# A change to a kernel

A Trainium2 kernel in raw Bass. Each change is traced through the code before it is run; then its result is given, and at the end why.

## The inputs

From the reference program:

~~~python
D_MODEL = 1024
BATCH = 1
SEQ = 512
DEPTH = 1
DEC_BATCH = 8
DEC_SEQ = 16
PAST_LEN = 512
CHUNK = 64
D_CONV = 1024
CONV_W = 3
N_RET_HEADS = 4
RET_DK = 256
RET_DV = 512
D_RET_QK = N_RET_HEADS * RET_DK
D_RET_V = N_RET_HEADS * RET_DV
D_FF = 2816
ROPE_BASE = 10000.0
LN_EPS = 1e-5
GN_EPS = 1e-6
ALPHA = (2 * DEPTH) ** 0.25
BETA = (8 * DEPTH) ** -0.25
SPLITS = (D_CONV, D_CONV, D_CONV, D_RET_QK, D_RET_QK, D_RET_V, D_RET_V, D_MODEL, D_MODEL)
D_IN = sum(SPLITS)
kernel_name = "hybrid_shortconv_retention_macaron_deepnorm_step"
_drawn_inputs = setup_inputs
def setup_inputs(seed: int = 0) -> dict:
    key = jax.random.key(seed)
    ks = jax.random.split(key, 24)
    f32 = jnp.float32
    def nrm(k, shape, scale):
        return jax.random.normal(k, shape, f32) * scale
    def gain(k):
        return 1.0 + nrm(k, (DEPTH, D_MODEL), 0.02)
    def bias(k):
        return nrm(k, (DEPTH, D_MODEL), 0.02)
    col_scale = jnp.concatenate([
        jnp.full((n,), BETA if i in (2, 5) else 1.0, f32) for i, n in enumerate(SPLITS)])
    return {
        "x_prompt": nrm(ks[0], (BATCH, SEQ, D_MODEL), 1.0),
        "x_sample": nrm(ks[1], (DEC_BATCH, DEC_SEQ, D_MODEL), 1.0),
        "cache_conv": nrm(ks[2], (DEPTH, DEC_BATCH, CONV_W - 1, D_CONV), 1.0),
        "state_ret": nrm(ks[3], (DEPTH, DEC_BATCH, N_RET_HEADS, RET_DK, RET_DV), 1.0),
        "ln1_g": gain(ks[4]),
        "ln1_b": bias(ks[5]),
        "ffn1_w_up": nrm(ks[6], (DEPTH, D_MODEL, 2 * D_FF), D_MODEL ** -0.5),
        "ffn1_w_down": nrm(ks[7], (DEPTH, D_FF, D_MODEL), BETA * D_FF ** -0.5),
        "w_in": nrm(ks[8], (DEPTH, D_MODEL, D_IN), D_MODEL ** -0.5) * col_scale,
        "conv_w": nrm(ks[9], (DEPTH, CONV_W, D_CONV), CONV_W ** -0.5),
        "w_conv_br": nrm(ks[10], (DEPTH, D_CONV, D_MODEL), BETA * D_CONV ** -0.5),
        "w_ret_br": nrm(ks[11], (DEPTH, D_RET_V, D_MODEL), BETA * D_RET_V ** -0.5),
        "w_out": nrm(ks[12], (DEPTH, D_MODEL, D_MODEL), BETA * D_MODEL ** -0.5),
        "ln2_g": gain(ks[13]),
        "ln2_b": bias(ks[14]),
        "ffn2_w_up": nrm(ks[15], (DEPTH, D_MODEL, 2 * D_FF), D_MODEL ** -0.5),
        "ffn2_w_down": nrm(ks[16], (DEPTH, D_FF, D_MODEL), BETA * D_FF ** -0.5),
        "ln3_g": gain(ks[17]),
        "ln3_b": bias(ks[18]),
    }
def setup_inputs(seed=0):
    import zlib
    import numpy as np
    out = dict(_drawn_inputs(seed))
    spreads = {}
    factors = {'ln2_g': 2.717, 'ln2_b': 2.836, 'ln3_g': 2.875, 'ln3_b': 2.903}
    for name, (base, spread) in spreads.items():
        noise = np.random.default_rng([zlib.crc32(name.encode()), seed]).standard_normal(out[name].shape)
        drawn = base * np.exp(spread * noise) if base else spread * noise
        out[name] = __import__('jax').numpy.asarray(drawn.astype(out[name].dtype))
    for name, factor in factors.items():
        out[name] = (out[name] * factor).astype(out[name].dtype)
    return out
~~~

## The kernel

This version passes the check below. Parts that the changes do not touch are left out, as marked.

~~~python
from contextlib import ExitStack
import concourse.bass as bass
import numpy as np
from concourse import mybir
D = 1024
NP, NS_, TS = 512, 8, 16
NT = NP + NS_ * TS
TT = NT // 128
PT = NP // 128
HALF = NT // 2
KT = D // 128
D_FF = 2816
FT = D_FF // 128
PAIRS = 10
GROUPS = (2, 4, 4, 4, 4, 4)
H, DK, DV = 4, 256, 512
PAST_LEN = 512
ALPHA = 2.0 ** 0.25
# ... lines 19 to 26 stand in the diff
FFN_CHUNKS = 4 + FT
QUADS = 2 * PAIRS
NQRAW = 2
HEAD_CHUNKS = 12
# ... lines 31 to 59 left out
class Count:
    def __init__(self, at=0):
        self.at = at
    def __call__(self, more=0):
        return self.at + more
    def past(self, n):
        return self.at >= n
    def add(self, k=1):
        self.at += k
A11, S12, A12, S3, A22, S4 = range(6)
SLOT = {A11: 0, S12: 1, A12: 3, S3: 4, A22: 5, S4: 6}
def operand_order(stage):
    order = [(0, what) for what in range(6)]
    quads, group = QUAD_COUNT[stage], QUAD_GROUP[stage]
    for q in range(quads):
        starts, ends = q % group == 0, q % group == group - 1
        if starts and q + 1 < quads:
            order.append((q + 1, A11))
        if q + 1 < quads:
            order += [(q + 1, S12), (q + 1, A12), (q + 1, S3)]
            if not ends and q + 2 < quads:
                order.append((q + 2, A11))
# ... lines 82 to 84 left out
PLACE = [{item: n for n, item in enumerate(operand_order(stage))} for stage in range(3)]
P1, P6, P7, P4 = range(4)
def chain_order(stage):
    order = []
    quads, group = QUAD_COUNT[stage], QUAD_GROUP[stage]
    for q in range(quads):
        if q % group == 0:
            order.append((q, P1))
        order += [(q, P6), (q, P7)]
        if q % group != group - 1:
            order.append((q + 1, P1))
        order.append((q, P4))
    assert len(order) == len(set(order)) == 4 * quads
    return order
LINK = [{item: n for n, item in enumerate(chain_order(stage))} for stage in range(3)]
# ... lines 100 to 104 left out
    return local(n) + more >= QUAD_COUNT[stage_of(n)]
def chained(n, product):
    stage = stage_of(n)
    return 4 * QUAD_START[stage] + LINK[stage][local(n), product] + 1
# ... lines 109 to 114 stand in the diff
    f32, f32r = mybir.dt.float32, mybir.dt.float32r
    ALU, ACT = mybir.AluOpType, mybir.ActivationFunctionType
    ctx = ExitStack()
    with ctx:
        def sb(name, shape, dt=f32):
            return ctx.enter_context(nc.sbuf_tensor(name, shape, dt))
        def sem(name):
            return ctx.enter_context(nc.semaphore(name))
        z = sb("z", [128, TT, D])
        xh_at = (nc.sbuf_base + 31) // 32 * 32
        xh = sb("xh", [128, KT, NT], f32r)
        xl_at = (nc.sbuf_base + 31) // 32 * 32
        xl = sb("xl", [128, KT, NT], f32r)
# ... lines 128 to 133 left out
        mv = sb("mv", [128, TT + 1, 2])
# ... lines 135 to 167 left out
        xin = Region(h_at).take("xin", [128, KT, NT])
# ... lines 169 to 215 left out
        ps = ctx.enter_context(nc.psum_tensor("ps", [128, 8, 512], f32))
# ... lines 217 to 229 left out
        psum_full, psum_free = sem("psum_full"), sem("psum_free")
# ... lines 231 to 239 left out
        gate_r_in, mix_in = ([sem(f"{name}{i}") for i in range(KT // 2)] for name in ("gate_r_in", "mix_in"))
        merged_sum, merged_hi, merged_ready = sem("merged_sum"), sem("merged_hi"), sem("merged_ready")
        dve_step = sem("dve_step")
        act_done = sem("act_done")
# ... lines 244 to 250 stand in the diff
        packed = sem("packed")
        keys_masked = sem("keys_masked")
        conv_ready = sem("conv_ready")
        state_in = [sem(f"state_in{i}") for i in range(4)]
# ... lines 255 to 258 left out
        def cols(k, w, of):
            return of[:, k * w:(k + 1) * w]
# ... lines 261 to 274 left out
        def pair(b):
            return ps[:, b:b + 2, 0:HALF]
# ... lines 277 to 280 left out
        def gated_parts(n):
            dp, pt = (n // 2, n % 2) if n < 4 else (n - 4, None)
            dvs = slice(2 * dp, 2 * dp + 2)
            if n < 4:
                def part(t):
                    return t[:, dvs, 256 * pt:256 * pt + 256].rearrange("p k (t r) -> p t k r", t=2)
                tmp = ogt[:, 512 * pt:512 * pt + 512].rearrange("p (t k r) -> p t k r", t=2, k=2)
                return part(ogh), part(ogl), tmp, part(sg)
# ... lines 289 to 296 left out
        def _(sync):
            ck, qk = Count(), Count()
# ... lines 299 to 305 left out
            def load_quad(stage):
# ... lines 307 to 309 left out
                for part, what in ((0, S3), (1, A22)):
# ... lines 311 to 313 left out
                    sync.dma_start(qraw[:, slot, :], a["quads"][2 * n + part]).then_inc(quad_loaded[slot], 16)
                qk.add()
            def load_x(n):
                half, ks = X_PIECES[n]
                c, f = slice(half * HALF, (half + 1) * HALF), slice(ks[0], ks[-1] + 1)
                sync.dma_start(xin[:, f, c], a["x_T"][:, f, c]).then_inc(x_in[n], 16)
# ... lines 320 to 389 left out
            assert (ck.at, qk.at) == (CHUNKS, sum(QUAD_COUNT))
        @block.gpsimd
        def _(pool):
            ck, hk, qk = Count(FIRST_HI), Count(FIRST_HI), Count()
            def high(n):
                while hk.at < min(n, CHUNKS):
                    c = hk.at
                    if c >= NSPL:
                        pool.wait_ge(chunk_used, c - NSPL + 1)
                    pool.dma_start(wh[:, c % NSPL, :], a["weights"][c]).then_inc(hi_loaded[c % NSPL], 16)
                    hk.add()
            def low():
                c = ck.at
                high(c + 1)
                r = c % NSPL
                pool.wait_ge(raw_loaded[r], 16 * (c // NSPL + 1))
                pool.wait_ge(hi_loaded[r], 16 * (c // NSPL + 1 - len(range(r, FIRST_HI, NSPL))))
                pool.tensor_tensor(wl[:, r, :], raw[:, r, :], wh[:, r, :].bitcast(f32),
                                   ALU.subtract).then_inc(chunk_split, 1)
                ck.add()
            def sums(stage):
                n = qk.at
                if n == QUAD_START[stage] + QUAD_COUNT[stage]:
# ... lines 413 to 421 left out
                    pool.wait_ge(quad_ready, operand(n - 1, S3))
                pool.tensor_tensor(qs[:, 2, :], qraw[:, c0, 0:512], qraw[:, c0, 512:1024],
                                   ALU.add).then_inc(pool_sums, 1)
                qk.add()
# ... lines 426 to 431 stand in the diff
                sums(2 * k)
                if k == 1:
                    high(ck(2))
                    low()
                high(ck(2))
                low()
                low()
                sums(2 * k)
                for g in range(1, len(GROUPS)):
                    high(ck(3))
                    for _ in range(3):
                        sums(2 * k)
                        low()
                    sums(2 * k)
# ... lines 446 to 454 stand in the diff
                    low()
                for _ in range(len(PROJECTIONS) - 5):
                    sums(1)
            ffn(0)
            projections()
            for _ in range(KT - 1 + H * HEAD_CHUNKS + KT - 1):
                high(ck(2))
                low()
            low()
            ffn(1)
        @block.tensor
        def _(pe):
            ck, bk, hr, zr, hd, kc = (Count() for _ in range(6))
# ... lines 468 to 484 left out
            def chunk():
                s = ck.at % NSPL
                ck.add()
                if ck() > FIRST_HI:
                    pe.wait_ge(chunk_split, ck(-FIRST_HI))
                elif ck() > 1:
                    pe.wait_ge(first_low, ck(1))
                return s
            def idle_products(n, b):
                for _ in range(n):
                    mm(ps[:, b, 0:HALF], ones[:, 0:128], ones[:, :], True, True)
            def unit(w_of, x_hi, x_lo, kts, x_wait=None, skipped=0):
                b = bank(2)
                for half in range(2):
                    c = slice(half * HALF, (half + 1) * HALF)
                    for k in range(kts):
                        if x_wait:
                            x_wait(half, k)
# ... lines 503 to 513 stand in the diff
                        if half == 1:
                            last.then_inc(psum_full, 2)
                            owed[0] = chunk_each
            def unit_of_chunk(x_hi=xh, x_lo=xl, x_wait=None):
                s = chunk()
                unit(lambda k: (cols(k, 128, wh[:, s, :]), cols(k, 128, wl[:, s, :])), x_hi, x_lo, KT, x_wait)
                owed[0] = True
            def natural(n_chunks, l_hi, l_lo, before=None, ends_stage=False, led=None):
                b0 = bk.at - LEAD if led is not None else bk.at
                def product(s, k, t):
# ... lines 524 to 526 left out
                    last = mm3(ps[:, (b0 + t) % 8, :], (l_hi[:, k, tok], l_lo[:, k, tok]),
                               (cols(kk, 512, wh[:, s, :]), cols(kk, 512, wl[:, s, :])),
                               k == 0, k == 2 * n_chunks - 1)
                    if k == 2 * n_chunks - 1:
                        last.then_inc(psum_full, 1)
                for c in range(n_chunks - 3 * ends_stage):
                    leads = led is not None and c == 0
                    s = led if leads else chunk()
# ... lines 535 to 540 left out
                if ends_stage:
                    slots = []
                    for tiles in (range(EARLY), range(EARLY, TT)):
                        for n in range(3):
                            c = n_chunks - 3 + n
                            if tiles[0] == 0:
                                slots.append(chunk())
                                before(2 * c + 1)
                            for t in tiles:
                                for kk in range(2):
                                    product(slots[n], 2 * c + kk, t)
                            owed[0] = tiles[0] > 0
            def last_down(led, h0):
                b0 = bk.at - LEAD
                def product(s, half, k, t):
                    at = (t + 3 * half) if t < EARLY else 2 * EARLY + 2 * half + (t - EARLY)
# ... lines 557 to 559 left out
                    last = mm3(ps[:, (b0 + at) % 8, :], (hh[:, k, tok], hl[:, k, tok]),
                               (cols(kk, 512, wh[:, s, :]), cols(kk, 512, wl[:, s, :])), k == 0, k == 3)
                    if k == 3:
                        last.then_inc(psum_full, 1)
# ... lines 564 to 578 left out
            def first_down():
                slots, b0 = [], bk.at
                def product(n, t, k):
                    tok = slice(t * 128, (t + 1) * 128)
                    last = mm3(ps[:, (b0 + n * TT + t) % 8, :], (hh[:, k, tok], hl[:, k, tok]),
                               (cols(k, 512, wh[:, slots[n], :]), cols(k, 512, wl[:, slots[n], :])), k == 0, k == 1)
                    if k == 1:
                        last.then_inc(psum_full, 1)
# ... lines 587 to 611 left out
            def product(bank_at, slot, x, start):
                for k in range(4):
                    last = mm3(ps[:, bank_at, 0:HALF], (cols(k, 128, wqh[:, slot, :]), cols(k, 128, wql[:, slot, :])),
                               (x[0][:, k, :], x[1][:, k, :]), start and k == 0, k == 3, adds=not start)
                return last
            first_half, second_half = slice(0, HALF), slice(HALF, NT)
            b11 = xh[:, 0:4, first_half], xl[:, 0:4, first_half]
            b21 = xh[:, 4:8, first_half], xl[:, 4:8, first_half]
            b22 = xh[:, 4:8, second_half], xl[:, 4:8, second_half]
# ... lines 621 to 627 left out
            def quad(n):
# ... lines 629 to 645 left out
                elif stage_of(n) != 1:
# ... lines 647 to 659 left out
                    pe.wait_ge(first_low, k // 4 + 1)
            def ffn(first):
                if not first:
                    first_units()
# ... lines 664 to 672 stand in the diff
                    led = None
                    if g:
                        for q in range(4):
                            led = quad(n)
# ... lines 677 to 680 left out
                    elif g < len(GROUPS) - 1:
                        for half in range(2):
                            natural(tiles // 2, hh, hl, lambda k: pe.wait_ge(h_ready, h0 + k + 1),
                                    led=None if half else led)
                    else:
# ... lines 686 to 691 stand in the diff
                        b = bank()
                        if q == 0 and t == EARLY - 1:
                            idle_products(IDLE_TILE, b)
# ... lines 695 to 725 stand in the diff
                    last = nc.tensor.transpose(cols(k, 128, ps[:, b, :]), src, ident[:, :])
                    if owed[0]:
                        owed[0] = False
                        last.then_inc(chunk_used, 1)
                last.then_inc(psum_full, 1)
# ... lines 731 to 733 left out
            def state_products(group, slots):
                for bb in slots:
                    kc.add()
                    pe.wait_ge(keys_masked, kc())
                    for d in range(2):
                        b = bank()
                        last = mm(ps[:, b, :], km[:, bb, d * 128:(d + 1) * 128],
                                  vp[:, (4 * group + bb) // 2, :], True, True)
                    last.then_inc(psum_full, 2)
            def cross(group, i):
# ... lines 744 to 746 left out
                for d in range(2):
                    for bb in range(4):
                        s = 16 * (4 * group + bb)
                        mm(ps[32 * bb:32 * bb + 32, b, :], qx[:, d, s:s + 32], cols(d, DV, state[:, bb, :]),
                           d == 0, False)
                for bb in range(4):
                    s = SC0[4] + 16 * (4 * group + bb)
                    last = mm(ps[32 * bb:32 * bb + 32, b, :], sc[:, s:s + 32], vs[:, :], False, True)
                last.then_inc(psum_full, 1)
            def head(i):
                u0 = bk.at
                natural(4, xh, xl)
# ... lines 759 to 761 left out
                for j in range(TT):
# ... lines 763 to 766 left out
                    for d in range(2):
                        last = mm3(ps[:, b, at:at + n], (kh[:, d, kt], kl[:, d, kt]),
                                   (qh[:, d, q0:q0 + n], ql[:, d, q0:q0 + n]), d == 0, d == 1)
                    if j != 3:
                        last.then_inc(psum_full, 1)
                for _ in range(2):
# ... lines 773 to 776 left out
                for t in range(PT):
                    b = bank()
                    for j in range(t + 1):
                        c = SC0[j] + (t - j) * 128
                        last = mm3(ps[:, b, :], (sch[:, c:c + 128], scl[:, c:c + 128]),
                                   (vh[:, j, :], vl[:, j, :]), j == 0, j == t)
                    last.then_inc(psum_full, 1)
# ... lines 784 to 791 left out
                for dp in range(2):
                    for t in range(0, PT, 2):
                        transposed([cols(2 * dp + k, 128, on[:, 1 + t + n, :]) for n in range(2) for k in range(2)])
                for dp in range(2):
                    transposed([cols(2 * dp + k, 128, o) for k in range(2) for o in (on[:, 0, :], on5[:, :])])
                for d in range(2):
                    b = bank()
                    c = slice(d * 128, (d + 1) * 128)
                    for j in range(PT):
                        last = mm3(ps[:, b, :], (knh[:, j, c], knl[:, j, c]), (vh[:, j, :], vl[:, j, :]),
                                   j == 0, j == PT - 1)
                    last.then_inc(psum_full, 1)
                assert bk.at - u0 == U_OUT
                for m in range(4):
                    s = chunk()
                    w_ofs = [lambda k, u=u: (cols(2 * k + u, 128, wh[:, s, :]), cols(2 * k + u, 128, wl[:, s, :]))
                             for u in range(2)]
                    if m == 0:
                        bank(4)
                        by_halves(bk.at - 4, w_ofs, (ogh, ogl), 4, lambda half: head_wait())
                    else:
                        for w_of in w_ofs:
                            unit(w_of, ogh, ogl, 4, skipped=SKIPPED if m == 3 and w_of is w_ofs[1] else 0)
                    owed[0] = True
                    if m == 0:
                        state_products(1, (2, 3))
                bk.add(SKIPPED)
# ... lines 819 to 825 stand in the diff
                    quad(PROJ + q)
                for _ in range(2):
                    unit_of_chunk()
                unit_of_chunk(zh, zl, lambda half, k: pe.wait_ge(conv_ready, k + 1))
                for _ in range(KT - 1):
# ... lines 831 to 838 left out
            for half in range(2):
                natural(4, xh, xl, lambda k: pe.wait_ge(merged_ready, k + 1), ends_stage=half == 1)
            begin_stage()
            ffn(False)
            assert ck.at == CHUNKS
        @block.scalar
        def _(act):
            bk, root, ad, sn, hi = (Count() for _ in range(5))
            roles, merged = {}, {}
            def result(ins):
                ad.add()
                ins.then_inc(act_done, 1)
            def copy(out, in_, **kw):
                return nc.scalar.activation(out, in_, ACT.Copy, **kw)
            def full(n=1):
                b = bk.at % 8
                bk.add(n)
                act.wait_ge(psum_full, bk())
                return b
# ... lines 858 to 860 left out
            def quad_hi_part(n, what):
# ... lines 862 to 868 left out
                hi.add()
                assert hi.at == operand(n, what)
                copy(quad_slot(wqh, what), quad_source(n, what)).then_inc(quad_hi, 1)
            def chain_copy(n, product, out, **kw):
                act.wait_ge(chain_full, chained(n, product))
                copy(out, ps[:, roles[n][0], 0:HALF], **kw).then_inc(chain_copied, 1)
            def first_copy(n):
                chain_copy(n, P1, pu[:, n % 2, 0, :])
            def plain_hi(n):
                act.wait_ge(plain_summed, n + 1)
                result(copy(hh[:, n % 2, :], h32[:, :]))
            def x_hi_parts(stage):
                for j, t in enumerate((0, 2, 1, 3)):
                    act.wait_ge(t_summed, 4 * stage + j + 1)
                    copy(th[:, t, :], t32[:, t, :]).then_inc(t_hi, 1)
            def window(ffn):
# ... lines 885 to 888 left out
                b = full(2)
# ... lines 890 to 901 left out
            def gate(n):
# ... lines 903 to 914 left out
                else:
                    at = 2 * (m // 2 % 2)
                    act.wait_ge(h_summed, m // 2 + 1)
                    copy(by_tile(hh[:, at:at + 2, :]), c).then_inc(h_hi, 1)
            def quad(n):
# ... lines 920 to 932 left out
                chain_copy(n, P7, pu[:, n % 2, 2, :], scale=-1.0)
# ... lines 934 to 941 left out
                chain_copy(n, P4, c[:, 2, :], scale=-1.0)
                if prepares:
                    quad_hi_part(n + 1, A22)
                full(banks_of(n))
# ... lines 946 to 956 left out
            def roots(c0, c1):
                root.add()
                act.wait_ge(root_asked, root())
                result(nc.scalar.activation(rt[:, 1, c0:c1], rt[:, 0, c0:c1], ACT.Sqrt))
            def roots_and_to_T():
                for tiles in (range(EARLY), range(EARLY, TT)):
# ... lines 963 to 975 stand in the diff
                act.dma_start(xin[:, f, c], a["x_T"][:, f, c]).then_inc(x_in[n], 16)
            def first_hi_part(c, part=slice(0, D)):
                act.wait_ge(raw_loaded[c % NSPL], 16 * (c // NSPL + 1))
                copy(wh[:, c % NSPL, part], raw[:, c % NSPL, part]).then_inc(first_hi, 1)
            for n, (half, ks) in enumerate(X_PIECES):
                c, f = slice(half * HALF, (half + 1) * HALF), slice(ks[0], ks[-1] + 1)
                act.wait_ge(x_in[n], 16)
                result(copy(xh[:, f, c], xin[:, f, c]))
# ... lines 984 to 997 left out
            act.wait_ge(z_ready, TT)
# ... lines 999 to 1012 left out
            def unit_gate(out):
                b = full(2)
                nc.scalar.activation(two(out), pair(b), ACT.Sigmoid).then_inc(gate_made, 1)
            def projections():
# ... lines 1017 to 1028 left out
                for k in range(KT):
                    act.wait_ge(conv_made, k // 2 + 1)
                    copy(zh[:, k, :], yr[:, k, :]).then_inc(conv_hi, 1)
# ... lines 1032 to 1047 left out
            def merge_hi(ms):
                for m in ms:
                    act.wait_ge(merged_sum, m + 1)
                    copy(xh[:, m, :], yr[:, m, :]).then_inc(merged_hi, 1)
# ... lines 1052 to 1056 left out
            def masked_keys(group):
                for bb in range(4):
                    st = 4 * group + bb
                    copy(km[:, bb, :], kp[:, st // 2, :].bitcast(f32),
                         scale=odd_even[:, st % 2:st % 2 + 1]).then_inc(keys_masked, 1)
# ... lines 1062 to 1067 left out
            def head(i):
# ... lines 1069 to 1110 left out
                for n in range(6):
                    act.wait_ge(psum_free, bk(1))
                    hi, _, tmp, _ = gated_parts(n)
# ... lines 1114 to 1140 left out
            act.wait_ge(z_ready, 2 * TT)
# ... lines 1142 to 1144 left out
            roots(EARLY, TT)
            for t in range(TT):
                act.wait_ge(z_ready, 2 * TT + t + 1)
# ... lines 1148 to 1155 left out
        def _(dve):
            bk, ad, st, hr, zr, root, lo = (Count() for _ in range(7))
            V = nc.vector
# ... lines 1159 to 1163 left out
            def full(n=1):
                b = bk.at % 8
                bk.add(n)
                dve.wait_ge(psum_full, bk())
                return b
            def act_result(n=1):
                ad.add(n)
                dve.wait_ge(act_done, ad())
            def tt(out, x, y, op):
                return V.tensor_tensor(out, x, y, op)
            def split(hi, lo, x):
                step(V.tensor_copy(hi, x))
                after()
                return tt(lo, x, hi.bitcast(f32), ALU.subtract)
            def quad_lo_part(n, what):
# ... lines 1179 to 1181 left out
                tt(quad_slot(wql, what), quad_source(n, what), quad_slot(wqh, what).bitcast(f32),
                   ALU.subtract).then_inc(quad_ready, 1)
# ... lines 1184 to 1188 left out
            def fourth_sum(n):
                dve.wait_ge(dve_sums, 2 * n + 1)
                if n:
                    dve.wait_ge(quad_ready, operand(n - 1, S4))
# ... lines 1193 to 1199 stand in the diff
                t0 = 4 * stage
                tt(n1, b11, b12, ALU.subtract).then_inc(t_summed, 1)
                tt(t3, b22, b12, ALU.subtract).then_inc(t_summed, 1)
                dve.wait_ge(t_summed, t0 + 1)
                V.scalar_tensor_tensor(out=n2, in0=n1, scalar=-1.0, in1=b22, op0=ALU.mult,
                                       op1=ALU.subtract).then_inc(t_summed, 1)
                dve.wait_ge(t_summed, t0 + 3)
                V.scalar_tensor_tensor(out=t4, in0=n2, scalar=-1.0, in1=b21, op0=ALU.mult,
                                       op1=ALU.subtract).then_inc(t_summed, 1)
            def x_lo_parts(stage):
                dve.wait_ge(t_summed, 4 * stage + 4)
                for j, t in enumerate((0, 2, 1, 3)):
                    dve.wait_ge(t_hi, 4 * stage + j + 1)
                    tt(tl[:, t, :], t32[:, t, :], th[:, t, :].bitcast(f32), ALU.subtract).then_inc(t_ready, 1)
            def plain_tile(u):
                act_result()
                b = full(2)
# ... lines 1217 to 1219 left out
                b = full(2)
                tt(two(h32[:, :]), pair(b), s, ALU.mult).then_inc(psum_free, 2)
                dve.wait_ge(psum_free, bk())
                V.memset(mv[:, TT, 0:1], 0.0).then_inc(plain_summed, 1)
                act_result()
                tt(hl[:, u, :], h32[:, :], hh[:, u, :].bitcast(f32), ALU.subtract).then_inc(h_ready, 1)
            def h_lo_part(n):
# ... lines 1227 to 1230 left out
                tt(by_tile(hl[:, at:at + 2, :]), quad_tile(1), by_tile(h.bitcast(f32)),
                   ALU.subtract).then_inc(h_ready, 2)
# ... lines 1233 to 1236 left out
            def conv_prompt(j, m):
# ... lines 1238 to 1240 left out
                step(V.tensor_scalar(y[:, 0:NP], u[:, 0:NP], conv_weight(2, c), None, ALU.mult))
                for n in (1, 0):
                    late = 2 - n
                    after()
                    step(V.scalar_tensor_tensor(out=y[:, late:NP], in0=u[:, 0:NP - late], scalar=conv_weight(n, c),
                                                in1=y[:, late:NP], op0=ALU.mult, op1=ALU.add))
            def conv_sample(j):
# ... lines 1248 to 1253 left out
                for n in (1, 0):
                    late = 2 - n
# ... lines 1256 to 1284 left out
            def quad(n):
# ... lines 1286 to 1288 left out
                _, y, w = bank_roles(bk.at % 8)
# ... lines 1290 to 1309 left out
                tt(c[:, 3, :], pu[:, n % 2, 2, :], ps[:, w, 0:HALF], ALU.subtract).then_inc(c22_made, 1)
# ... lines 1311 to 1319 left out
                tt(c[:, 0:2, :], pu[:, n % 2, 0:2, :], ps[:, y:y + 2, 0:HALF], ALU.add).then_inc(psum_free, banks_of(n))
# ... lines 1321 to 1330 left out
            def banks_freed(n):
                bk.add(n)
                V.memset(mv[:, TT, 0:1], 0.0).then_inc(psum_free, n)
            def projections():
# ... lines 1335 to 1353 left out
                for k in range(KT):
                    dve.wait_ge(conv_hi, k + 1)
                    tt(zl[:, k, :], yr[:, k, :], zh[:, k, :].bitcast(f32), ALU.subtract).then_inc(conv_ready, 1)
# ... lines 1357 to 1390 left out
            def down(scale, half, tiles=range(TT), residual=z):
                for t in tiles:
                    b = full()
                    zt = cols(half, 512, z[:, t, :])
                    V.scalar_tensor_tensor(out=zt, in0=ps[:, b, :], scalar=scale, in1=cols(half, 512, residual[:, t, :]),
                                           op0=ALU.mult, op1=ALU.add).then_inc(psum_free, 1)
                dve.wait_ge(psum_free, bk())
            def inv_root(c0, c1, eps):
                var, r, inv, t = mv[:, c0:c1, 1], rt[:, 1, c0:c1], rt[:, 2, c0:c1], rt[:, 3, c0:c1]
                root.add()
                V.tensor_scalar(rt[:, 0, c0:c1], var, eps, None, ALU.add).then_inc(root_asked, 1)
                act_result()
                step(V.reciprocal(inv, r))
# ... lines 1404 to 1408 left out
                step(V.tensor_scalar(t, t, -0.5, 1.5, ALU.mult, ALU.add))
# ... lines 1410 to 1412 left out
            def moments(half, tiles):
                for t in tiles:
                    step(V.bn_stats(stats[:, t, 6 * half:6 * half + 6], cols(half, 512, z[:, t, :])))
            def inv_deviation(tiles):
                after()
                for t in tiles:
                    step(V.bn_aggr(mv[:, t, :], stats[:, t, :]))
                after()
                inv_root(tiles[0], tiles[-1] + 1, LN_EPS / ALPHA ** 2)
            def scale_and_shift(tiles):
                for t in tiles:
                    step(V.scalar_tensor_tensor(out=z[:, t, :], in0=z[:, t, :], scalar=mv[:, t, 0:1],
                                                in1=lng[:, :], op0=ALU.subtract, op1=ALU.mult))
                    after()
                    V.scalar_tensor_tensor(out=z[:, t, :], in0=z[:, t, :], scalar=rt[:, 2, t:t + 1],
                                           in1=lnb[:, :], op0=ALU.mult, op1=ALU.add).then_inc(z_ready, 1)
            def end_stage(k, scale, transpose=True, after_ffn=True):
                early, late = range(EARLY), range(EARLY, TT)
                if not after_ffn:
                    moments(0, range(TT))
                else:
                    for t in early:
                        down(scale, 0, [t])
                        moments(0, [t])
                residual = z if after_ffn else z_kept
                for t in early:
                    down(scale, 1, [t], residual)
                    moments(1, [t])
                inv_deviation(early)
                dve.wait_ge(ln_in, 32 * k)
# ... lines 1443 to 1452 stand in the diff
                inv_deviation(late)
# ... lines 1454 to 1467 stand in the diff
                   ALU.subtract).then_inc(first_low, 1)
            V.memset(ones[:, :].bitcast(f32), 1.0).then_inc(ones_made, 1)
            for n, (half, ks) in enumerate(X_PIECES):
                c, f = slice(half * HALF, (half + 1) * HALF), slice(ks[0], ks[-1] + 1)
                act_result()
                tt(xl[:, f, c], xin[:, f, c], xh[:, f, c].bitcast(f32), ALU.subtract).then_inc(x_ready, 1)
# ... lines 1474 to 1481 left out
            step(V.memset(qx[:, :, 128:144], 0.0))
            step(V.memset(sc[:, 1408:1424], 0.0))
            step(V.memset(vp[96:128, :, :].bitcast(f32), 0.0))
            step(V.memset(kp[96:128, :, :].bitcast(f32), 0.0))
            dve.wait_ge(rope_in, 32)
            def rotate(raw_tile):
# ... lines 1488 to 1493 left out
                step(tt(rot[:, 0, :], rope[:, 0, :], rot[:, 0, :], ALU.subtract))
# ... lines 1495 to 1499 left out
            def normalise(b, c, out):
                V.tensor_scalar(out, ps[:, b, :], mv[:, c, 0:1], rt[:, 2, c:c + 1],
                                ALU.subtract, ALU.mult).then_inc(psum_free, 1)
            def signal_head():
                after()
                V.memset(rt[:, 3, 5:6], 0.0).then_inc(head_ready, 1)
            def gated(n):
                b = full()
                _, _, tmp, silu = gated_parts(n)
                if n < 4:
                    tt(tmp, ps[:, b, :].rearrange("p (t k r) -> p t k r", t=2, k=2), silu,
                       ALU.mult).then_inc(psum_free, 1)
                else:
                    tt(tmp.rearrange("p k (s r) -> p k s r", s=NS_),
                       ps[:, b, :].rearrange("p (k s r) -> p k s r", k=2, s=NS_)[:, :, :, 0:TS],
                       silu.rearrange("p k (s r) -> p k s r", s=NS_), ALU.mult).then_inc(psum_free, 1)
            def gated_lo(n):
                act_result()
                hi, lo, tmp, _ = gated_parts(n)
                step(tt(lo, tmp, hi.bitcast(f32), ALU.subtract))
            def head(i):
# ... lines 1521 to 1529 left out
                for t in range(TT):
                    b = full()
                    act_result(1 if t < PT else 2)
                    hi, lo = (vh[:, t, :], vl[:, t, :]) if t < PT else (v4[0][:, :], v4[1][:, :])
                    tt(lo, ps[:, b, :], hi.bitcast(f32), ALU.subtract).then_inc(psum_free, 1)
                for t in range(TT):
                    full()
                    act_result()
                    hi, lo = (knh[:, t, :], knl[:, t, :]) if t < PT else (k4[0][:, :], k4[1][:, :])
                    split(hi, lo, kd[:, t % 2, :]).then_inc(psum_free, 1)
# ... lines 1540 to 1587 left out
                for half in range(2):
                    act_result()
                    s, b = cols(half, HALF, sg[:, 3, :]), full()
                    tt(s, ps[:, b, 0:HALF], s, ALU.mult).then_inc(psum_free, 1)
# ... lines 1592 to 1610 left out
                for d in range(2):
                    b = full()
                    V.tensor_copy(sp[:, d, :], ps[:, b, :]).then_inc(psum_free, 1)
# ... lines 1614 to 1630 left out
                def merge_lo(m):
                    dve.wait_ge(merged_hi, m + 1)
                    tt(xl[:, m, :], yr[:, m, :], xh[:, m, :].bitcast(f32), ALU.subtract).then_inc(merged_ready, 1)
# ... lines 1634 to 1669 left out
def decay_tables():
# ... lines 1671 to 1674 left out
    scale = f(DK ** -0.5)
# ... lines 1676 to 1689 left out
    half = DK // 2
# ... lines 1691 to 1717 left out
        for tiles in GROUPS:
# ... lines 1719 to 1730 left out
    for first, units in (("gc", (0, 1)), ("gr", (0, 1, 6, 7))):
# ... lines 1732 to 1741 left out
    for half in range(2):
# ... lines 1743 to 1790 left out
~~~

## The check

Each version is built for the chip and then run in the instruction-level simulator with its race detector on. The run must end, and the outputs must be finite and agree with the reference within bounds. A version can fail by a data race, a semaphore race, a deadlock, NaN or inf, wrong values, a read of memory that it has not written, or a refusal by the build. The simulator fills memory that was never written with NaN and refuses most reads of bytes that still belong to an earlier tile.

## Change 1, to the kernel above

~~~diff
--- before.py
+++ after.py
@@ -19,8 +19,9 @@
 LN_EPS, GN_EPS = 1e-5, 1e-6
 ROPE_BASE = 10000.0
 EARLY = 3
+FIRST_UNITS = 3
 FIRST_HI = 4
-IDLE_START, IDLE_FOURTH, IDLE_TILE, IDLE_UNITS, IDLE_LATE = 45, 18, 24, 8, 14
+IDLE_START, IDLE_TILE, IDLE_UNITS, IDLE_LATE = 24, 8, 12, 14
 LEAD = 1
 X_PIECES = [(half, range(k, k + 2)) for half in range(2) for k in range(0, KT, 2)]
 NSPL = 3
@@ -109,6 +110,9 @@
 def operand(n, what):
     stage = stage_of(n)
     return 6 * QUAD_START[stage] + PLACE[stage][local(n), what] + 1
+def transposed_bank(b, t, q):
+    n = 2 * (t - EARLY) + q
+    return b if t < EARLY else (b + 5 + n) % 8
 def bank_roles(b):
     return (0, 6, 7) if b == 6 else (b, (b + 1) % 8, (b + 2) % 8)
 def build_layer(nc, a):
@@ -244,7 +248,7 @@
         x_ready = sem("x_ready")
         h_ready = sem("h_ready")
         plain_summed = sem("plain_summed")
-        x_kept = sem("x_kept")
+        x_kept, x_low = sem("x_kept"), sem("x_low")
         z_ready = sem("z_ready")
         root_asked = sem("root_asked")
         head_ready = sem("head_ready")
@@ -426,6 +430,7 @@
             def ffn(k):
                 if k == 1:
                     high(ck(3))
+                    pool.wait_ge(z_ready, TT + EARLY)
                     low()
                     low()
                     low()
@@ -446,9 +451,13 @@
                     low()
             def projections():
                 sums(1)
-                for _ in range(4):
-                    high(ck(2))
-                    low()
+                high(ck(3))
+                pool.wait_ge(z_ready, EARLY)
+                low()
+                low()
+                low()
+                high(ck(2))
+                low()
                 sums(1)
                 for _ in range(3):
                     sums(1)
@@ -503,11 +512,13 @@
                         last = mm3(ps[:, b + half, 0:HALF], w_of(k), (x_hi[:, k, c], x_lo[:, k, c]),
                                    k == 0, k == kts - 1)
                     last.then_inc(psum_full, 1 + (skipped if half else 0))
-            def by_halves(own, w_ofs, x, kts, before_half, chunk_each=False):
+            def by_halves(own, w_ofs, x, kts, before_half, chunk_each=False, before_unit=None):
                 for half in range(2):
                     before_half(half)
                     c = slice(half * HALF, (half + 1) * HALF)
                     for u, w_of in enumerate(w_ofs):
+                        if before_unit:
+                            before_unit(half, u)
                         for k in range(kts):
                             last = mm3(ps[:, (own + 2 * u) % 8 + half, 0:HALF], w_of(k),
                                        (x[0][:, k, c], x[1][:, k, c]), k == 0, k == kts - 1)
@@ -664,9 +675,7 @@
                 if first:
                     pe.wait_ge(ones_made, 1)
                     idle_products(IDLE_START, 0)
-                for u in range(0 if first else 2, 4):
-                    if first and u == 3:
-                        idle_products(IDLE_FOURTH, bk.at % 8)
+                for u in range(0 if first else FIRST_UNITS, 4):
                     unit_of_chunk(x_wait=x_piece if first and u == 0 else None)
                 n = 0 if first else QUAD_START[2]
                 for g, tiles in enumerate(GROUPS):
@@ -686,6 +695,7 @@
                         last_down(led, h0)
                     hr.add(tiles)
             def to_T(tiles):
+                kept = zr.at // TT * 2 * TT
                 for t in tiles:
                     zr.add()
                     for q in range(2):
@@ -695,31 +705,40 @@
                         if q == 0:
                             pe.wait_ge(z_ready, zr())
                         for k in range(4):
-                            last = nc.tensor.transpose(cols(k, 128, ps[:, b, :]),
+                            last = nc.tensor.transpose(cols(k, 128, ps[:, transposed_bank(b, t, q), :]),
                                                        cols(4 * q + k, 128, z[:, t, :]), ident[:, :])
                             if owed[0]:
                                 owed[0] = False
                                 last.then_inc(chunk_used, 1)
                         last.then_inc(psum_full, 1)
                 if tiles[0] == 0:
-                    pe.wait_ge(psum_free, bk(-6))
-                    idle_products(IDLE_UNITS, bk.at % 8)
+                    pe.wait_ge(x_low, kept + 1)
+                    pe.wait_ge(x_kept, kept + 1)
+                    idle_products(IDLE_UNITS, bk(-2 * EARLY) % 8)
                 else:
-                    idle_products(IDLE_LATE, bk(1) % 8)
-                pe.wait_ge(psum_free, bk())
+                    idle_products(IDLE_LATE, bk(-2) % 8)
+                pe.wait_ge(x_low, kept + 2 * (tiles[-1] + 1))
             def begin_stage():
                 to_T(range(EARLY))
                 bk.add(2 * (TT - EARLY))
             def first_units():
-                own = bk.at
+                own, kept = bk.at, (zr.at - EARLY) * 2
                 w_ofs = [lambda k, s=s: (cols(k, 128, wh[:, s, :]), cols(k, 128, wl[:, s, :]))
-                         for s in (chunk(), chunk())]
+                         for s in [chunk() for _ in range(FIRST_UNITS)]]
                 def before_half(half):
                     if half == 1:
                         bk.at = own - 2 * (TT - EARLY)
+                        pe.wait_ge(x_kept, kept + 2 * EARLY)
                         to_T(range(EARLY, TT))
-                        bk.add(4)
-                by_halves(own, w_ofs, (xh, xl), KT, before_half, chunk_each=True)
+                        bk.add(2 * FIRST_UNITS)
+                def before_unit(half, u):
+                    if half == 1:
+                        pe.wait_ge(x_kept, kept + 2 * EARLY + u + 1)
+                    elif u < 2:
+                        pe.wait_ge(x_kept, kept + 2 * u + 3)
+                    else:
+                        pe.wait_ge(psum_free, own - 10)
+                by_halves(own, w_ofs, (xh, xl), KT, before_half, chunk_each=True, before_unit=before_unit)
             def transposed(srcs, done=True):
                 b = bank()
                 for k, src in enumerate(srcs):
@@ -819,7 +838,7 @@
                 state_products(0, range(4))
             def projections():
                 first_units()
-                for _ in range(2):
+                for _ in range(4 - FIRST_UNITS):
                     unit_of_chunk()
                 assert bk.at == PROJ_BANKS
                 for q in range(len(PROJECTIONS)):
@@ -963,13 +982,18 @@
                     roots(tiles[0], tiles[-1] + 1)
                     to_T(tiles)
             def to_T(tiles):
+                pieces = []
                 for t in tiles:
                     for q in range(2):
-                        b = full()
+                        b = transposed_bank(full(), t, q)
                         part = slice(4 * q, 4 * q + 4), slice(t * 128, (t + 1) * 128)
                         x = four(ps[:, b, :])
-                        copy(xin[:, part[0], part[1]], x).then_inc(x_kept, 1)
                         result(copy(xh[:, part[0], part[1]], x))
+                        pieces.append((part, x))
+                    if t < EARLY or t == TT - 1:
+                        for part, x in pieces:
+                            copy(xin[:, part[0], part[1]], x).then_inc(x_kept, 1)
+                        pieces.clear()
             for n in range(1, len(X_PIECES), 2):
                 half, ks = X_PIECES[n]
                 c, f = slice(half * HALF, (half + 1) * HALF), slice(ks[0], ks[-1] + 1)
@@ -1193,7 +1217,6 @@
                 tt(qs[:, 3, :], qs[:, 1, :], quad_source(n, A12), ALU.add).then_inc(dve_sums, 1)
             def x_sums(stage):
                 dve.wait_ge(psum_free, bk())
-                dve.wait_ge(x_kept, 2 * TT * stage)
                 b11, b12 = xin[:, 0:4, 0:HALF], xin[:, 0:4, HALF:NT]
                 b21, b22 = xin[:, 4:8, 0:HALF], xin[:, 4:8, HALF:NT]
                 n1, n2, t3, t4 = (four(t32[:, j, :]) for j in range(4))
@@ -1443,10 +1466,12 @@
                 scale_and_shift(early[:2])
                 if after_ffn:
                     down(scale, 0, late)
-                down(scale, 1, late, residual)
                 scale_and_shift(early[2:])
                 if transpose:
                     to_T(early)
+                down(scale, 1, late, residual)
+                if transpose:
+                    transposed_freed(k, early)
                 if after_ffn:
                     moments(0, late)
                 moments(1, late)
@@ -1454,14 +1479,19 @@
                 scale_and_shift(late)
                 if transpose:
                     to_T(late)
+                    transposed_freed(k, late)
+            def transposed_freed(k, tiles):
+                dve.wait_ge(x_low, 2 * TT * (k - 1) + 2 * (tiles[-1] + 1))
+                dve.wait_ge(x_kept, 2 * TT * (k - 1) + 2 * (tiles[-1] + 1))
+                V.memset(mv[:, TT, 0:1], 0.0).then_inc(psum_free, 2 * len(tiles))
             def to_T(tiles):
                 for t in tiles:
                     for q in range(2):
-                        b = full()
+                        b = transposed_bank(full(), t, q)
                         act_result()
                         part = slice(4 * q, 4 * q + 4), slice(t * 128, (t + 1) * 128)
                         tt(xl[:, part[0], part[1]], ps[:, b, :].rearrange("p (a b) -> p a b", a=4),
-                           xh[:, part[0], part[1]].bitcast(f32), ALU.subtract).then_inc(psum_free, 1)
+                           xh[:, part[0], part[1]].bitcast(f32), ALU.subtract).then_inc(x_low, 1)
             def first_low_part(c, made, part=slice(0, D)):
                 dve.wait_ge(first_hi, made)
                 tt(wl[:, c % NSPL, part], raw[:, c % NSPL, part], wh[:, c % NSPL, part].bitcast(f32),
~~~

### Trace

1. The diff, hunk by hunk.
- Constants: adds FIRST_UNITS = 3 and changes the idle counts.
- `transposed_bank`: late transposes move to bank (b + 5 + n) % 8.
- Semaphores: adds `x_low`.
- Pool: `ffn` and `projections` wait on `z_ready` before three `low()` calls.
- PE: `by_halves` gains `before_unit`; `ffn` starts at unit 3; `to_T` waits on `x_low` and `x_kept`; `first_units` takes three chunks; `projections` runs one further unit.
- ACT: `to_T` copies to `xh` first and to `xin` later.
- DVE: `x_sums` drops its `x_kept` wait. `end_stage` moves `down(scale, 1, late, residual)` behind `to_T(early)` and adds `transposed_freed`. `to_T` now increments `x_low` in place of `psum_free`.

2. Bank numbers at the end of ffn 1. Let B be the bank count where the last downs start on every queue. PE's `last_down` uses `at = (t + 3 * half) if t < EARLY else 2 * EARLY + 2 * half + (t - EARLY)`. Early tiles take B+0..B+5, late half 0 takes B+6 and B+7, and late half 1 takes B+8 and B+9. `begin_stage` then transposes the three early tiles into B+10..B+15 and adds 4, so `own` = B+20.

3. Late transposes. `bk.at = own - 4` gives B+16..B+19. With B = 0 mod 8, b is 0, 1, 2, 3 and n is 0, 1, 2, 3, which gives banks 5, 7, 1, 3. The three units own banks 4/5, 6/7 and 0/1. Half 0 writes 4, 6 and 0.
- Bank 4 held the third early transpose, and `kept + 3` covers it.
- Bank 6 held the fifth, and `kept + 5` covers it.
- Bank 0 held late down B+8. `pe.wait_ge(psum_free, own - 10)` asks for B+10, which is the ten downs freed.

So PE expects the late half-1 downs to be counted in `psum_free` before the transposes, in banks B+8 and B+9.

4. Late bank 5 held the sixth early transpose. `x_kept` at `kept + 2 * EARLY` precedes `to_T(range(EARLY, TT))`, and `x_low` at `kept + 6` precedes it through the early `to_T`. Banks 7 and 3 held early results and are covered by the same two waits. Bank 1 held late down B+9, and the `own - 10` wait covers it. Half 1 of unit u waits for `kept + 7 + u`, which is that bank's `xin` copy, and the late `x_low` wait covers the DVE reads. The PE side is consistent.

5. Pool waits. `projections` asks for `z_ready` ≥ 3 and `ffn(1)` for TT + 3 = 8. These are supplied by `scale_and_shift` of the early tiles. Does PE need one of those low parts before `z_ready` can arrive? The three chunks belong to `first_units`, after the early `to_T`; the printed lines show no earlier need.

6. The removed wait in `x_sums` on `x_kept` 2·TT·stage. `transposed_freed(k, late)` waits on DVE for 2·TT·(k−1) + 10, which is the same value once the stage ends. That closes for the `xin` reads.

7. DVE order in `end_stage(1, ...)`, with real counts. Early half 0 takes `bk` B to B+3 and early half 1 to B+6. `down(scale, 0, late)` takes it to B+8. Each `down` adds one `psum_free` per tile, so `psum_free` = B+8. Its closing `dve.wait_ge(psum_free, bk())` asks for B+8 and is met.

8. Next comes `scale_and_shift(early[2:])`, which brings `z_ready` to 3, then `to_T(early)`. Each trip does `b = transposed_bank(full(), t, q)`. The first `full()` takes B+8 and the last B+13, and `bk` becomes B+14. For t < EARLY the function returns b unchanged. The first trip therefore reads the bank of late down B+8, while PE put that transpose in B+10. ACT's order did not change, so `xh` comes from B+10. The subtraction would pair the wrong bank, and `xl` would not be the low part. These trips finish: `psum_full` reaches B+16 from PE, and ACT supplies `act_done`. They increment `x_low` only, so `psum_free` stays at B+8.

9. Then `down(scale, 1, late, residual)` runs. Its two `full()` calls take B+14 and B+15, so `bk` = B+16. They wait for `psum_full` ≥ B+16, which PE's sixth early transpose supplies. Can PE reach it? The transposes need `z_ready` up to 3 and reused banks up to B+7 freed, which B+8 covers. The two operations add two to `psum_free`, giving B+10. The helper ends with `dve.wait_ge(psum_free, bk())`, which asks for B+16.

10. Who supplies the missing six? They come from `V.memset(mv[:, TT, 0:1], 0.0).then_inc(psum_free, 2 * len(tiles))` in `transposed_freed(k, early)`. That line is on the same DVE queue, after the wait. Every printed `psum_free` increment is a DVE one (`plain_tile`, `quad`, `banks_freed`, `down`, `normalise`, `gated` and `split` among them), and none belongs to ACT, PE or Pool in this phase. The sequencer cannot pass its own wait, so DVE stops at B+10 against B+16. PE finishes half 0, then its late `to_T` waits for `z_ready` 4, which never comes.

11. Correction to the mild reading in step 8: the shifted reads also touch ordering. PE's idle products write `bk(-2 * EARLY) % 8` = B+10 after `x_low` ≥ 1 and `x_kept` ≥ 1. DVE's third `to_T` trip reads B+10 and raises `x_low` only to 3. Nothing orders that read before the PE write. The Trainium skill's PSUM page says two engines in one bank and quadrant at once raise a collision. PE must finish tile 2's transposes first, so actual overlap depends on timing.

12. Weighing. Three consequences follow from the moved `down`: wrong `xl` values, an unordered bank access, and a DVE wait that only a later DVE instruction can meet. The wait is certain on every schedule at the first transposing `end_stage`, before any output is written. The unordered access comes slightly earlier and is the main alternative report. The forecast is a hang.

Verdict before the run: it deadlocks (chance of passing: 4 in 100).

### Result

The version failed with a data race.

~~~text
PsumBankConflict: PSUM bank conflict (core 0): PE WRITE(ps) and the earlier DVE READ(ps) both use PSUM bank 0, partitions 0-31, and nothing orders them: the earlier instruction is DVE instruction #342 and engine PE is only synchronized with DVE instructions through #340.
Prior Instruction I-17321 : DVE TensorTensor wait:S[act_done]>=16 out=[dt.float32r@xl_set+128:[[5120, 128], [640, 4], [1, 128]]] in=[dt.float32@ps_set:[[4096, 128], [1, 512]], dt.float32@xh_set+128:[[5120, 128], [640, 4], [1, 128]]] op=AluOpType.subtract  update:S[x_low]++1
Current Instruction I-4605 :  PE Matmult wait:S[x_kept]>=1 out=[dt.float32@ps_set:[[4096, 128], [1, 320]]] in=[dt.float32r@ones_set:[[320, 128], [1, 320]], dt.float32r@ones_set:[[320, 128], [1, 128]]] start_tensor_calc=True stop_tensor_calc=True tile_size=(128, 128) tile_position=(0, 0) 
~~~

## Trying a fix

Steps 8 and 11 found it: DVE #342, writing `xl_set+128`, is the third `to_T` trip (tile 1, `q` 0) on bank 0, count B+10, where PE's idle product waits only for the first trip. DVE must take the late downs first, as PE numbers them.

~~~diff
--- before.py
+++ after.py
@@ -1468,8 +1468,7 @@
                     down(scale, 0, late)
                 scale_and_shift(early[2:])
+                down(scale, 1, late, residual)
                 if transpose:
                     to_T(early)
-                down(scale, 1, late, residual)
-                if transpose:
                     transposed_freed(k, early)
                 if after_ffn:
~~~

The late downs take B+8 and B+9 and their closing wait asks for B+10, which they supply. The first `to_T` trip then reads B+10, so `x_low` 1 covers the idle products' bank, and `transposed_freed` brings `psum_free` to B+16 before the late transposes need B+12. The early scaling still precedes the late downs. The remaining risk is a second fault behind the first, in the rotated late banks, the idle banks or the left-out counts; those recounted agree. Chance of passing: 77 in 100.

The patched version failed with a data race.

~~~text
PsumBankConflict: PSUM bank conflict (core 0): DVE READ(ps) and the earlier Activation READ(ps) both use PSUM bank 0, partitions 0-31, and nothing orders them: the earlier instruction is Activation instruction #257 and engine DVE is only synchronized with Activation instructions through #255. Two engines may not access one 2048-byte PSUM bank within the same 32-partition quadrant at the same time, reads included and whether or not their bytes overlap (here partitions 0-127 on Activation and 0-127 on DVE): the bank is one single-ported RAM per partition and the hardware does not arbitrate. On trn2 the NEFF runs to completion and NRT reports TRAINIUM_NC_ERROR_TYPE_PSUM_COLLISION (NRT_EXEC_COMPLETED_WITH_ERR, code 1004), a colliding read can return corrupted data and a colliding Activation or DVE write is mostly dropped; measured for every pairing of a PE write, an Activation read or write and a DVE read or write in one block, clean across quadrants and across banks. Order the two with a semaphore wait, or put them on different banks. (neuron-cc's scheduler fences such pairs, in a pass 
~~~

### A second try, on top of the first

The first fault is gone; a second, which it hid, now shows. In the cut message, Activation #257 and DVE both read bank 0, and DVE knows Activation only through #255. ACT's early tile runs `xh` for q 0, `xh` for q 1, then `xin` for q 0. Taken in that order, #255 is the first `xh` copy and #257 the first `xin` copy, which reads the same bank again. DVE's `to_T` waits only for `act_done`, which the `xh` copy raises. Change 1 set this off by moving the `xin` copy behind that increment. The `xin` copy and the DVE subtraction need an order in every piece, late ones included. A DVE wait on `x_kept` would serve, but it holds `xl` behind `xin`; making ACT wait for each piece's `x_low` keeps the change's order.

~~~diff
--- before.py
+++ after.py
@@ -982,4 +982,5 @@
                     roots(tiles[0], tiles[-1] + 1)
                     to_T(tiles)
+            kept_at = Count()
             def to_T(tiles):
                 pieces = []
@@ -993,4 +994,6 @@
                     if t < EARLY or t == TT - 1:
                         for part, x in pieces:
+                            kept_at.add()
+                            act.wait_ge(x_low, kept_at())
                             copy(xin[:, part[0], part[1]], x).then_inc(x_kept, 1)
                         pieces.clear()
~~~

Each bank is now read by ACT for `xh`, by DVE for `xl`, then by ACT for `xin`. The count runs 1 to 10 per stage, as `x_low` does. No cycle is visible: a DVE trip needs only its own `xh` copy, and `transposed_freed` waits for `x_kept` after the last trip that ACT needs. PE already waits on both counts. Left-out ACT lines and later users of `xin` remain the risk, since the simulator stopped early in the transposes. Chance of passing: 80 in 100.

The patched version passed the check.

The run confirms that the two patches together pass; that version was not run on a chip. They cure both faults. The first gives up taking the early low parts before the late half-1 downs; the second makes ACT wait for `x_low` before every `xin` copy. Try 2 says "The count runs 1 to 10 per stage"; `kept_at` is never reset, so it runs on from 11 to 20 in the second stage, as `x_low` does. No other printed place needs mending.

## Why change 1 failed

The Trainium skill's PSUM page decides both faults: two engines in one bank and quadrant need an order, reads included. Before the change, DVE took all ten downs first and PE's idle products waited for those in `psum_free`; ACT's `xin` copy preceded the `xh` result that released DVE. On a chip, colliding reads mostly return wrong data, and change 1 also subtracts from the wrong bank whatever the timing.

The trace in hindsight. Step 12 went wrong by ranking "a hang" above an access that, in its words, "comes slightly earlier". Step 11 had already named the reported pair, then discounted it because "actual overlap depends on timing". The check asks whether anything orders the pair, and step 11 itself had found that nothing does. The blocked wait of steps 9 and 10 (B+10 against B+16) recounts correctly, but it stands later on DVE, and the run ended at the unordered pair before a hang could be reported. The patched version does not have it: `bk` is B+10 at that wait.

Step 8 said "ACT's order did not change". For the early tiles the banks did not, but the `xin` copies moved behind the `xh` copies. No step tested ACT's later copy against DVE's read of the bank that both should use.

Step 3's "B = 0 mod 8" was assumed; the first message gives 6. Its relative reuse argument survives. Step 4 named the wrong transpose: under its B = 0, bank 5 is B+13, which held the fourth early transpose, and the sixth (B+15) was in bank 7. The waits it cites cover all six, so its conclusion stands.

To carry over. When a consumer's work is reordered while each engine counts PSUM banks by its own `bk`, recount which bank each trip reads and which trip each partial wait covers. When two copies from one bank swap, check which of them the other engine's wait still covers, and rank an unordered pair that comes earlier above a later hang.
